# A change to a kernel

A Trainium2 kernel in Tile. Each change is traced through the code before it is run; then its result is given, and at the end why.

## The inputs

From the reference program:

~~~python
D_MODEL = 1024
BATCH = 1
SEQ = 256
DEPTH = 1
N_META = 16
GROUP_SIZE = 16
SSM_WIDTH = D_MODEL
N_GROUPS = SSM_WIDTH // GROUP_SIZE
STATE = 64
DT_MIN = 0.001
DT_MAX = 0.1
HEAD_DIM = 64
N_Q_HEADS = D_MODEL // HEAD_DIM
N_KV_HEADS = 2
GQA = N_Q_HEADS // N_KV_HEADS
Q_WIDTH = N_Q_HEADS * HEAD_DIM
KV_WIDTH = N_KV_HEADS * HEAD_DIM
WINDOW = 128
ATTN_BLOCK = 128
ROT_DIM = HEAD_DIM // 4
ROPE_THETA = 500000.0
IN_WIDTH = SSM_WIDTH + Q_WIDTH + 2 * KV_WIDTH + 2 * D_MODEL
N_EXPERTS = 32
TOP_K = 4
D_FF = D_MODEL
SWIGLU_LIMIT = 7.0
SWIGLU_ALPHA = 1.702
EXPERT_BLOCK = 128
RMS_EPS = 1e-5
NEG_INF = -1e30
kernel_name = "hybrid_s5_swa_moe_block"
~~~

The reference program's inputs, by name, type and shape:

~~~text
x: float32 [1, 256, 1024]
meta_tokens: float32 [16, 1024]
norm_mix: float32 [1, 1024]
w_in: float32 [1, 1024, 4352]
ssm_lam_re: float32 [1, 64, 64]
ssm_lam_im: float32 [1, 64, 64]
ssm_log_dt: float32 [1, 64]
ssm_b_re: float32 [1, 64, 64, 16]
ssm_b_im: float32 [1, 64, 64, 16]
ssm_c_re: float32 [1, 64, 16, 64]
ssm_c_im: float32 [1, 64, 16, 64]
ssm_d: float32 [1, 64, 16]
w_glu: float32 [1, 1024, 1024]
b_glu: float32 [1, 1024]
attn_sinks: float32 [1, 16]
w_br_ssm: float32 [1, 1024, 1024]
w_br_attn: float32 [1, 1024, 1024]
w_out: float32 [1, 1024, 1024]
norm_ffn: float32 [1, 1024]
w_router: float32 [1, 1024, 32]
b_router: float32 [1, 32]
w_gate_up: float32 [1, 32, 1024, 2048]
b_gate_up: float32 [1, 32, 2048]
w_down: float32 [1, 32, 1024, 1024]
b_down: float32 [1, 32, 1024]
norm_final: float32 [1024]
~~~

## The kernel

This version passes the check below. Parts that the changes do not touch are left out, as marked.

~~~python
import math
from contextlib import ExitStack
import ml_dtypes
import numpy as np
import concourse.bass as bass
import concourse.tile as tile
from concourse import mybir
from concourse.bass import ds
from concourse._compat import with_exitstack
F32 = mybir.dt.float32
F32R = mybir.dt.float32r
BF = mybir.dt.bfloat16
# ... lines 13 to 15 left out
OP = mybir.AluOpType
AX = mybir.AxisListType
D = 1024
NM = 16
NT = 256
L = NM + NT
E = 32
TS = 64
LIMIT = 7.0
ALPHA = 1.702
EPS = 1e-5
# ... lines 27 to 29 left out
AW = 8 * 272 + 768 + 2048
# ... lines 31 to 37 left out
def _constants():
# ... lines 39 to 46 left out
    for q0, nq, nk in QTILE:
        q, k = NM + q0 + (t[:, None] % nq), np.arange(nk)[None, :]
        ok = (k < NM) | ((k <= q) & (q - k < 128))
        mask.append(np.where(ok, 0.0, NEG))
# ... lines 51 to 58 left out
    c["iota64"] = np.broadcast_to(np.arange(1, 65, dtype=f), (128, 64))
    c["iota32"] = np.broadcast_to(np.arange(32, dtype=f), (128, 32))
    return {"consts": np.concatenate([c[n] for n, _ in _CONST], axis=1),
# ... lines 62 to 85 stand in the diff
        return sl.ap, sl
    def done(self, sl):
        if sl.keep:
            self.free.append(sl)
            self.pump()
    def retire(self, sl):
        sl.keep = False
        if sl in self.free:
            self.free.remove(sl)
    def idle(self, sl):
        return sl not in self.held[self.used:]
class Arena:
    def __init__(self, pool, n, name):
        self.t = pool.tile([128, n], F32, name=name)
    def __call__(self, o, *shape):
        n = int(np.prod(shape))
        v = self.t[:, o:o + n]
        if len(shape) > 1:
            ax = " ".join(f"a{i}" for i in range(len(shape)))
            v = v.rearrange(f"p ({ax}) -> p {ax}", **{f"a{i}": d for i, d in enumerate(shape)})
        return v
@with_exitstack
def hybrid_block(ctx: ExitStack, tc: tile.TileContext, x, meta, norm_mix, w_in, lam_re, lam_im, log_dt,
                 b_re, b_im, c_re, c_im, d_skip, w_glu, b_glu, sinks, w_br_ssm, w_br_attn, w_out,
                 norm_ffn, w_router, b_router, w_gate_up, b_gate_up, w_down, b_down, norm_final,
                 consts, constsb, out, n_exp=E):
    nc = tc.nc
    ctx.enter_context(tc.manual_schedule())
    V, S, T, G = nc.vector, nc.scalar, nc.tensor, nc.gpsimd
    def pool(name, bufs=1, **kw):
# ... lines 116 to 119 left out
    _, cp = pool("consts")
    ctx.push(_)
    U_ = 2048
    NB = 5
    _, rp = pool("ring")
    ctx.push(_)
    r0 = Arena(rp, NB * U_, "r0")
    ring = Ring(nc.sync)
    _, dp = pool("scratch", space=bass.MemoryType.DRAM)
    ctx.push(_)
    ph, ps = pool("psum", space=bass.MemoryType.PSUM)
    def cols(src, c0, n=256):
# ... lines 132 to 134 left out
    for i in [0, 1, 2, 3] + [8] + [4, 5, 6, 7] + list(range(9, 17)):
        ring.add(cols(w_in, 256 * i))
    for i in range(4):
        ring.add(cols(w_glu[0], 256 * i))
    for i in range(4):
        ring.add(cols(w_br_ssm[0], 256 * i))
    for i in range(4):
        parts = []
        for par in range(2):
            ap = w_br_attn[0][512 * par:512 * par + 512, 256 * i:256 * i + 256].rearrange("(c p) n -> p c n", p=64)
            parts.append((lambda t, par=par: t[64 * par:64 * par + 64].rearrange("p (k n) -> p k n", n=256), ap))
# ... lines 146 to 166 stand in the diff
    _, pA = pool("mixer")
    ctx.push(_)
    aA = Arena(pA, AW, "aA")
# ... lines 170 to 172 left out
    G.memset(zb, 0.0)
    warm = cp.tile([128, 1], F32, name="warm")
    G.memset(warm, 0.0)
    S.activation(warm, warm, AF.Exp)
    nhalf = cp.tile([128, 1], F32, name="nhalf")
    G.memset(nhalf, -0.5)
    xt = cp.tile([128, 2, D], F32, name="xt")
# ... lines 180 to 182 left out
    xm = uTf[:, :D]
    xs = x[0].rearrange("(t p) d -> p t d", p=128)
    nc.sync.dma_start(out=ct[:, :128], in_=consts[:, :128])
    nc.sync.dma_start(out=xt[:, 0], in_=xs[:, 0])
# ... lines 187 to 192 stand in the diff
    G.dma_start(out=lamt[:, 0], in_=lam_re[0].rearrange("(j a) p -> j (a p)", a=2))
    G.dma_start(out=lamt[:, 1], in_=lam_im[0].rearrange("(j a) p -> j (a p)", a=2))
    ldt = p_s.tile([32, 2], F32, name="ldt")
    G.dma_start(out=ldt, in_=log_dt[0].rearrange("(j a) -> j a", a=2))
    cv, o = {}, 0
    for n, wd in _CONST:
        cv[n] = ct[:, o:o + wd]
# ... lines 200 to 208 stand in the diff
    for i, a in enumerate((b_re, b_im)):
        nc.sync.dma_start(out=bct[i], in_=a[0].rearrange("(j a) p h -> (a p) j h", a=2))
    e0 = r0(U_ * 3, 2 * U_)
    for i, a in enumerate((c_re, c_im)):
        t = e0[:32, 2048 * i:2048 * i + 2048]
        for par in range(2):
# ... lines 215 to 221 stand in the diff
        G.tensor_tensor(r[:n], ms[:n], nhalf[:n], op=OP.pow)
        return r
    def bank(tag, name, bufs):
        return ps.tile([128, 512], F32, tag=tag, name=name, bufs=bufs)
    def mm_bank():
        return bank("mm", "pu", 2)
    def tr_bank():
        return bank("tr", "pt", 2)
    def bank2():
        return ps.tile([128, 2, 512], F32, tag="sc", name="sc", bufs=2)
    def keep_clock(out, w, x_, n):
        for _ in range(n):
# ... lines 234 to 249 left out
    hnT = aA(0, 8, L)
    hn = [pK.tile([128, 8 * L], F32R, tag="pa", name=n, bufs=2).rearrange("p (k n) -> p k n", k=8) for n in ("hnh", "hnl")]
    def turn(pt, k, tiles=(0, 1, 2)):
        for i in tiles:
            _, n, c = spans[i]
            T.transpose(pt[:, c:c + n], srcs[i][:n, 128 * k:128 * k + 128], ident[:n, :n])
    banks = []
    for _ in range(2):
        b2 = bank2()
        banks += [b2[:, 0], b2[:, 1]]
    banks += [mm_bank(), tr_bank()]
    for k in range(6):
# ... lines 262 to 269 stand in the diff
    for i, n, c in (spans[2], spans[0], spans[1]):
        T.matmul(aux[:, 64 + c:64 + c + n], r[i][:n].to_broadcast([n, 128]), ident[:n, :n], start=True, stop=True)
    rbc = p_s.tile([128, L], F32, name="rbc")
    S.activation(rbc, aux[:, 64:64 + L], AF.Copy)
    def norm(k):
        V.scalar_tensor_tensor(hnT[:, k], banks[k][:, :L], nmix[:, k:k + 1], rbc, op0=OP.mult, op1=OP.mult)
    G.tensor_copy(lamt[:, 2].rearrange("j (a p) -> j a p", a=2), ldt[:, :, None].to_broadcast([32, 2, 64]))
    for i in range(3):
        T.transpose(aux[:, 64 + L + 32 * i:64 + L + 32 * i + 32], lamt[:, i], ident[:32, :32])
    for k in range(6):
        norm(k)
        S.activation(hn[0][:, k], hnT[:, k], AF.Copy)
    lam = p_s.tile([128, 3, 32], F32, name="lam")
    V.tensor_copy(lam, aux[:, 64 + L:160 + L].rearrange("p (c j) -> p c j", c=3))
    V.tensor_scalar(bglu, bglu, 0.5, None, op0=OP.mult)
    U, wt, pus = [], {}, {}
    ud = dp.tile([D, 4, PADJ + NJ], F32, name="ud")
    kt = aA(8 * L, 3, 128)
# ... lines 288 to 294 stand in the diff
        return w.rearrange("p (k n) -> p k n", n=256), sl
    def take(key, h):
        if h == 0:
            wt[key] = unit()
        return wt[key]
    def load_U(i):
        ut = p_s.tile([128, 16, NJ], F32, tag="U", name="U", bufs=4)
# ... lines 302 to 305 left out
        U.append(ut)
    class Early:
# ... lines 308 to 320 left out
        def used(self):
# ... lines 322 to 326 left out
        def products(self):
            if self.kind == "q":
                if self.h == 0:
                    pus[self.i] = mm_bank().rearrange("p (t n) -> p t n", t=2)
                pu = pus[self.i]
                pairs = ((hn[0], self.a), (hn[1], self.a), (hn[0], self.b)) if self.split else ((hnT, self.v),)
# ... lines 333 to 340 left out
            else:
                c = NM if self.kind == "gate" else 0
                self.pu = pu = mm_bank()[:, :L - c]
                pairs = ((self.a, hn[0]), (self.a, hn[1]), (self.b, hn[0])) if self.split else ((self.v, hnT),)
# ... lines 345 to 369 left out
    def step(n, eng=None, fill=None):
# ... lines 371 to 373 left out
        for _ in fill or ():
            for _ in range(3):
                next(pr, None)
        for _ in pr:
# ... lines 378 to 383 left out
    for k, _ in enumerate(early[0].products()):
# ... lines 385 to 391 left out
    G.memset(uT[:, :, :, 0:PADJ], 0.0)
    early[0].after()
    for k in range(0, 8, 2):
        V.tensor_tensor(hn[1][:, k:k + 2], hnT[:, k:k + 2], hn[0][:, k:k + 2].bitcast(F32), op=OP.subtract)
    early[2].hi()
    snk = cp.tile([128, 20], F32, name="snk")
    G.dma_start(out=snk[:, :16], in_=bass.AP(tensor=sinks.tensor, offset=sinks.offset, ap=[[0, 128], [1, 16]]))
    for c in range(4):
        G.dma_start(out=snk[32 * c:32 * c + 32, 16:], in_=bass.AP(tensor=sinks.tensor, offset=sinks.offset + c,
                                                                 ap=[[0, 32], [4, 4]]))
    cb = cp.tile([128, 384], BF, name="cb")
    G.dma_start(out=cb, in_=constsb[:, MASKW:])
# ... lines 404 to 410 stand in the diff
            self.q = []
        def __getattr__(self, op):
            return lambda *a, **kw: self.q.append(lambda: getattr(V, op)(*a, **kw))
# ... lines 414 to 418 left out
    def tmp(name, shape=None):
        return p_s.tile([128] + list(shape or [32]), F32, name=name)
    MAGIC = 12582912.0
    def exp_precise(dst, src, nm):
# ... lines 423 to 434 left out
        notes.scalar_tensor_tensor(dst, q, 1.0, ni.bitcast(F32), op0=OP.add, op1=OP.mult)
# ... lines 436 to 469 left out
        eng.tensor_tensor(dr, ar, br, op=OP.mult)
        eng.tensor_tensor(t1, ai, bi, op=OP.mult)
        eng.tensor_tensor(di, ar, bi, op=OP.mult)
        eng.tensor_tensor(t2, ai, br, op=OP.mult)
        eng.tensor_tensor(dr, dr, t1, op=OP.subtract)
        eng.tensor_tensor(di, di, t2, op=OP.add)
# ... lines 476 to 510 left out
    def turn_bc(i):
        pb = tr_bank()
# ... lines 513 to 525 left out
    G.dma_start(out=maskb, in_=constsb[:, :MASKW])
    bd = e0[:, 2048:].rearrange("p (a b c) -> p a b c", a=2, b=32)
    def turn_kv():
        for j, dst, tiles in ((0, kt, spans), (1, vt, [(i, n, c) for i, (c, n) in enumerate(KTILE)])):
# ... lines 530 to 538 left out
    def turned(ch):
        wb = WB.pop(ch)
        wbT = p_s.tile([128, 2, 4, 128], F32, tag="wbT", name="wbT", bufs=2)
        for ri in range(2):
            pt = ps.tile([128, 4, 128], F32, tag="tr", name="pt", bufs=2)
            for j in range(4):
                T.transpose(pt[:, j], wb[:, ri, j].rearrange("p k h -> p (k h)"), ident)
            S.activation(wbT[:, ri], pt, AF.Copy)
        if ch + WBN < 8:
            WB[ch + WBN] = state_weights(ch + WBN)
        return wbT
# ... lines 550 to 557 left out
    for ch in range(8):
# ... lines 559 to 563 left out
        pu = bank2()
# ... lines 565 to 571 left out
        for j2 in range(2):
            j0 = 4 * ch + 2 * j2
            S.activation(st[:, :, j0:j0 + 2], pu[:, j2, :4 * NJ].rearrange("p (j r t) -> p r j t", j=2, r=2), AF.Copy)
        if ch == 5:
            for par in range(2):
                S.activation(bd[64 * par:64 * par + 64, :, :, 16 * par:16 * par + 16], bb[64 * par:64 * par + 64], AF.Copy)
# ... lines 578 to 580 left out
    for i in range(2):
        S.activation(rec_ps[:, 32 * i:32 * i + 32], pw[:, 0, 8], AF.Copy)
        S.activation(rec_ps[:, 64 + 32 * i:96 + 32 * i], pw[:, 1, 8], AF.Copy, scale=1 - 2.0 * i)
    pw4 = pS.tile([128, 2, 4, 32], F32, name="pw4")
# ... lines 585 to 592 stand in the diff
    zT = Z(0, 8, NT)
    def rotate(v, n, i, nh):
        c = rope[:n, i, 0][:, None, :].to_broadcast([n, nh, 8])
# ... lines 596 to 598 left out
        for dst, a, b, op in ((r[0], x1, c, OP.mult), (r[1], x2, s, OP.mult), (r[2], x2, c, OP.mult),
                              (r[3], x1, s, OP.mult), (x1, r[0], r[1], OP.subtract), (x2, r[2], r[3], OP.add)):
            G.tensor_tensor(dst, a, b, op=op)
    def recurrence():
        sv = st.rearrange("p r j t -> p (r j) t")
# ... lines 604 to 621 left out
        for dst, a, b, op in ((cc[:, 0], c_re_, pr, OP.mult), (t1, c_im_, pi, OP.mult), (cc[:, 1], c_re_, pi, OP.mult),
                              (t2, c_im_, pr, OP.mult), (cc[:, 0], cc[:, 0], t1, OP.subtract),
                              (cc[:, 1], cc[:, 1], t2, OP.add)):
# ... lines 625 to 631 left out
        for _ in range(beside[n]):
# ... lines 633 to 636 left out
    for _ in rec:
        pass
# ... lines 639 to 643 left out
    for half in range(2):
        pk = tr_bank()[:, :384].rearrange("p (m n) -> p m n", m=4)
        for j in range(16 * half, 16 * half + 16):
            c0 = 32 * (j % 4)
            for ri in range(2):
# ... lines 649 to 655 stand in the diff
    qT = X(0, 8, NT)
    G.memset(kT[64:, 0], 0.0)
    G.memset(kT[:64, 1], 0.0)
    def turn_qk():
        pt = tr_bank()
        for i, n, c in spans:
            T.transpose(pt[:, c:c + n], kt[:n, i], ident[:n, :n])
        for par in range(2):
            S.activation(kT[64 * par:64 * par + 64, par], pt[64 * par:64 * par + 64, :L], AF.Copy)
        for i in range(2):
            for h in range(2):
                pt = tr_bank().rearrange("p (c n) -> p c n", c=4)
                for c in range(4):
                    T.transpose(pt[:, c], qt[:, i, 128 * (4 * h + c):128 * (4 * h + c) + 128], ident)
                S.activation(qT[:, 4 * h:4 * h + 4, 128 * i:128 * i + 128], pt, AF.Copy)
    mT = X(0, 8, NT)
    pools = {}
    act = {"n": [t[:, :, NM:] for t in hn]}
    def act_pair(name):
        if name in "sm":
# ... lines 676 to 682 stand in the diff
        def hi(self):
            w, sl = take((self.kind, self.i), self.h)
            h = self.h
            v = w[:, 4 * h:4 * h + 4] if self.kind == "out" else w[:, :, 128 * h:128 * h + 128]
            sh = [128, 4, 256] if self.kind == "out" else [128, 8, 128]
            if self.n < 2:
                self.a, self.b = (b[:, self.n].rearrange("p (k n) -> p k n", k=8) for b in wbuf)
# ... lines 690 to 699 stand in the diff
            if self.kind == "out":
                if self.h == 0:
                    pus[self.i] = bank2()
                pu = pus[self.i]
                hi, lo = act["m"]
                for t in range(2):
                    ts = slice(128 * t, 128 * t + 128)
                    for k4 in range(4):
                        k = 4 * self.h + k4
                        T.matmul(pu[:, t, :256], hi[:, k, ts], self.a[:, k4], start=(k == 0), stop=False)
                        T.matmul(pu[:, t, :256], hi[:, k, ts], self.b[:, k4], start=False, stop=False)
                        T.matmul(pu[:, t, :256], lo[:, k, ts], self.a[:, k4], start=False, stop=(k == 7))
# ... lines 712 to 718 left out
        def e1(self):
# ... lines 720 to 722 left out
            elif self.kind == "glu":
                self.x = pools["pa"].tile([128, NT], F32, tag="sg", name="sg", bufs=2)
                S.activation(self.x, self.pu, AF.Tanh, scale=0.25, bias=bglu[:, m:m + 1])
        def e2(self):
            m = self.m
            if self.kind == "glu":
                V.scalar_tensor_tensor(self.x, self.x, 1.0, zT[:, m], op0=OP.add, op1=OP.mult)
            elif self.kind == "ssm":
                V.scalar_tensor_tensor(mT[:, m], gt[0][:, m], 1.0, self.pu, op0=OP.add, op1=OP.mult)
            elif self.kind == "attn":
                mx = pools["pa"].tile([128, NT], F32, tag="sg", name="mx", bufs=2)
                V.scalar_tensor_tensor(mx, gt[1][:, m], 1.0, self.pu, op0=OP.add, op1=OP.mult)
                V.scalar_tensor_tensor(mT[:, m], mT[:, m], 0.25, mx, op0=OP.mult, op1=OP.add)
# ... lines 736 to 742 stand in the diff
            elif self.kind == "out" and self.h:
                cs_ = slice(256 * self.i, 256 * self.i + 256)
                for t in range(2):
                    sq = pools["pa"].tile([128, NT], F32, tag="sg", name="sq", bufs=2)
                    S.activation(sq, xt[:, t, cs_], AF.Square, accum_out=sqp[:, t, self.i:self.i + 1])
        def e4(self):
            if self.kind in ("glu", "attn"):
                hi, lo = act[{"glu": "s", "attn": "m"}[self.kind]]
                V.tensor_tensor(lo[:, self.m], self.x, hi[:, self.m].bitcast(F32), op=OP.subtract)
        def turn_out(self):
            if self.kind == "out" and self.h:
# ... lines 754 to 800 left out
    for m in range(0, 8, 2):
        py = bank2()
# ... lines 803 to 825 left out
        for x_ in late:
            next(x_, None)
        late.append(gelu())
        if m < 6:
            next(late[-1])
    turn_qk()
    nc.sync.dma_start(out=bf[:, :512], in_=b_gate_up[0].rearrange("e (q n) -> (e q) n", q=4))
# ... lines 833 to 841 stand in the diff
    ha, pools["pa"] = pool("attn")
    pa = pools["pa"]
    late_ = pL.tile([128, U_], F32, name="late_")
    aT = aA(8 * L + 768, 8, NT)
# ... lines 846 to 850 left out
    PT = (Sc, W2)
    st_ = {}
    def scores(n):
# ... lines 854 to 859 left out
        sv = sc[:p, 0].rearrange("p (c n) -> p c n", c=4) if i == 0 else sc[:p, :, :nk]
# ... lines 861 to 869 left out
    def maxima(n):
        i, par, hs_ = steps[n]
        sv, pe, sm = st_[n]
# ... lines 873 to 878 left out
    def exps(n):
        sv, pe, sm = st_[n]
# ... lines 881 to 884 left out
        _, pe, sm = st_[n]
# ... lines 886 to 895 left out
        _, nq, nk = QTILE[i]
# ... lines 897 to 909 left out
    def values(n):
# ... lines 911 to 915 left out
        for kk in range(len(pr[0])):
            for par in range(2):
                kn = KTILE[kk][1]
                T.matmul(po[64 * par:64 * par + 64], vt[:kn, kk, 64 * par:64 * par + 64], pr[par][kk],
                         start=(kk == 0), stop=(kk == len(pr[0]) - 1), tile_position=(0, 64 * par),
# ... lines 921 to 923 left out
    for q in range(4):
        cuts.setdefault(4 + q // 2, []).append(("z", 2 * q, zT[:, 2 * q:2 * q + 2]))
        cuts.setdefault(19 + q // 2, []).append(("a", 2 * q, aT[:, 2 * q:2 * q + 2]))
# ... lines 927 to 933 stand in the diff
            act_pair(names[n])
        if n < N:
# ... lines 936 to 942 left out
        if n < 2:
            next(late[-1], None)
# ... lines 945 to 950 left out
        for nm, k, src in cuts.get(n, []):
# ... lines 952 to 958 left out
        for nm, k, src in cuts.get(n, []):
# ... lines 960 to 974 left out
            at(-2).logits()
        if n == 8:
# ... lines 977 to 995 stand in the diff
    ctx.push(_)
    ring.slots([pK.tile([128, 8 * L], F32, tag="pa", name="ws", bufs=2)[:, :U_], pX.tile([128, U_], F32, name="wx")])
    xes = [xw[:, 1024 * i:1024 * i + 1024].rearrange("p (k n) -> p k n", k=8) for i in range(2)]
    ring.retire(s_acc)
    ring.retire(s_y)
    acc = aA(0, 2, D)
# ... lines 1002 to 1005 left out
    slot = cp.tile([128, 2, E], F32, name="slot")
# ... lines 1007 to 1009 left out
    V.tensor_reduce(ms, sqp, axis=AX.X, op=OP.add)
    V.tensor_scalar(ms, ms, 1.0 / D, EPS, op0=OP.mult, op1=OP.add)
    G.tensor_tensor(rs2, ms, nhalf.to_broadcast([128, 2]), op=OP.pow)
# ... lines 1013 to 1033 left out
    hm, pm = pool("moe")
    hp2, pq = pool("psum2", space=bass.MemoryType.PSUM)
    def bank(tag, name):
        return pq.tile([128, 512], F32, tag=tag, name=name, bufs=2)
    selrow = lambda e: sel3[:, e:e + 1].to_broadcast([96, TS])
    def gate_up_bias(selr):
        pgu = (bank("g", "pgt"), bank("u", "pup"))
        for i, p_ in enumerate(pgu):
            for hf in range(2):
                c = D * i + 512 * hf
                T.matmul(p_[64 * hf:64 * hf + 64], selr, b3[:, c:c + 512], start=True, stop=False,
                         tile_position=(0, 64 * hf), skip_group_check=True)
# ... lines 1046 to 1065 left out
    def gather(xe, oh, n):
        for k in range(0, 8, 2):
            pg = bank("t", "pg")[:, :2 * n].rearrange("p (k n) -> p k n", k=2)
# ... lines 1069 to 1073 left out
    def gates_T(gT, a, ga, b=None, gb=None):
# ... lines 1075 to 1082 left out
        for hf in range(2):
# ... lines 1084 to 1086 left out
    def gate_up(xk, wk, pgu, mid=None):
        pg, pu = pgu
        for k in range(8):
            rhs, fin = wk(k)
            lhs = xk(k)
            for c, p_ in ((0, pg), (D, pu)):
                for hf in range(2):
                    T.matmul(p_[64 * hf:64 * hf + 64], lhs, rhs[:, c + 512 * hf:c + 512 * hf + 512],
                             start=False, stop=(k == 7), tile_position=(0, 64 * hf), skip_group_check=True)
            if fin:
                fin()
            if mid:
# ... lines 1099 to 1108 stand in the diff
        pt = bank("t", "pt").rearrange("p (q n) -> p q n", q=4)
        for q in range(4):
            T.transpose(pt[:, q], hid[:, 128 * q:128 * q + 128], ident)
# ... lines 1112 to 1119 stand in the diff
                rhs, fin = wc(c)
                lhs = hT_[:, c % 4, 64 * (c // 4):64 * (c // 4) + 64]
            else:
# ... lines 1123 to 1134 stand in the diff
            for hf in range(2):
                pc = bank("y", "pc")
                T.matmul(pc, gT[:, hf, t], y[:, hf], start=True, stop=True)
                cs_ = slice(512 * hf, 512 * hf + 512)
                V.tensor_tensor(acc[:, t, cs_], (acc if started else xt)[:, t, cs_], pc, op=OP.add)
                if then:
                    then(t, hf)
        started.append(1)
    XE, GT, HID, Y = {}, {}, {}, {}
    slot_col = lambda e: (lambda t: slot[:, t, e:e + 1])
    gate_col = lambda e: (lambda t: gate[:, t, e:e + 1])
    def gates_of(e0, n):
        gT = pm.tile([128, 2, 2, 128], F32, tag="gT", name="gT", bufs=3)
        gates_T(gT, *((slot_col(e0), gate_col(e0), slot_col(e0 + 1), gate_col(e0 + 1))[:2 * n]))
        GT[e0] = gT
# ... lines 1150 to 1160 left out
    def ring_w(_):
        w, sl = ring.get()
        return w, lambda: ring.done(sl)
    def ring_d(last):
        cur = {}
        def wc(c):
            if c % 2 == 0 or (last and c == 7):
                cur["w"], cur["s"] = ring.get()
            half = c % 2 if not (last and c == 7) else 0
            fin = (lambda sl=cur["s"]: ring.done(sl)) if c % 2 or (last and c == 6) else None
            return cur["w"][:, D * half:D * half + D], fin
        return wc
# ... lines 1173 to 1194 stand in the diff
    next(pend)
    ov = out[0].rearrange("(t p) d -> p t d", p=128)
    ssf = cp.tile([128, 2, 2], F32, name="ssf")
    rsf = cp.tile([128, 2], F32, name="rsf")
# ... lines 1199 to 1220 stand in the diff
            if e == 0:
# ... lines 1222 to 1237 stand in the diff
            pl = bank("t", "pl")
            T.matmul(pl[:, :E], trib[:, 128:], sel[:, 0], start=True, stop=False)
            T.matmul(pl[:, :E], trib[:, 128:], sel[:, 1], start=False, stop=True)
            V.tensor_copy(cnt, pl[:, :E])
# ... lines 1242 to 1250 stand in the diff
            with tc.If(ce > TS):
                col = pm.tile([128, 4], F32, name="col")
                for t in range(2):
                    V.tensor_copy(col[:, t:t + 1], slot[:, t, ds(ei, 1)])
                    V.tensor_copy(col[:, 2 + t:3 + t], gate[:, t, ds(ei, 1)])
                srow = pm.tile([96, TS], BF, name="srow")
                V.tensor_copy(srow, sel3[:, ds(ei, 1)].to_broadcast([96, TS]))
                for b in range(1, NT // TS):
                    V.tensor_scalar(col[:, 0:2], col[:, 0:2], float(TS), None, op0=OP.subtract)
                    s_col, g_col = (lambda t: col[:, t:t + 1]), (lambda t: col[:, 2 + t:3 + t])
                    oh4 = aA(8 * L + 384, 2, 2, TS)[:, :, 0]
                    one_hot(oh4, s_col, rs_col)
                    xe = xes[0][:, :, :TS]
                    for _ in gather(xe, oh4, TS):
# ... lines 1265 to 1279 stand in the diff
                    down(hid_T(hid), wc, srow, ys[0], 0)
                    combine(gT, ys[0])
        nf = nf_banks()
        for t in range(2):
            for hf in range(2):
                squares(t, hf)
        last(nf)
# ... lines 1287 to 1294 left out
def kernel(**inputs):
# ... lines 1296 to 1301 left out
    for name in _INS + ["consts", "constsb"]:
# ... lines 1303 to 1305 left out
        args.append(nc.dram_tensor(f"in_{name}_dram", a.shape, mybir.dt.from_np(a.dtype), kind="ExternalInput").ap())
    for i, (shape, dtype) in enumerate(_OUTS):
        dt = mybir.dt.from_np(np.dtype(dtype))
        args.append(nc.dram_tensor(f"out_{i}_dram", shape, dt, kind="ExternalOutput").ap())
# ... lines 1310 to 1313 left out
~~~

## The check

Each version is built for the chip and then run in the instruction-level simulator with its race detector on. The run must end, and the outputs must be finite and agree with the reference within bounds. A version can fail by a data race, a semaphore race, a deadlock, NaN or inf, wrong values, a read of memory that it has not written, or a refusal by the build. The simulator fills memory that was never written with NaN and refuses most reads of bytes that still belong to an earlier tile. Tile gives a tile its slot at its first write; tiles of one tag take their slots in the order in which the code first writes them, while other ready work may be reordered; a deadlock over slots is found when the kernel is built. The race detector takes semaphore waits and drains, with what follows from them, as order. Queue order serves between TensorE's matmuls and transposes, except in the row-tile case below; on another engine it does not order a compute instruction's write after an earlier compute instruction's read, whatever the distance. It also counts as data races, when nothing orders them, two engines on one PSUM bank and 32-partition quadrant, reads included; two matmuls from different row tiles of one tiling mode into one bank and quadrant; and two Pool instructions in which different Q7 cores both read or both write the same 16 partitions, the cores being counted from each operand's start partition. A wait on an engine's compute instruction covers its earlier compute instructions. Most reads of SBUF or PSUM bytes last written under another tensor's name are refused, padding included.

## Change 1, to the kernel above

~~~diff
--- before.py
+++ after.py
@@ -62,24 +62,60 @@
             "constsb": np.concatenate([c[n] for n, _ in _CONSTB], axis=1).astype(ml_dtypes.bfloat16)}
 class Slot:
     def __init__(self, ap):
-        self.ap, self.keep = ap, True
+        self.ap, self.keep, self.mate, self.pair, self.first = ap, True, None, None, False
 class Ring:
     def __init__(self, eng):
         self.eng = eng
-        self.todo, self.held, self.free, self.used = [], [], [], 0
+        self.todo, self.held, self.free, self.used, self.half = [], [], [], 0, None
     def add(self, parts):
-        self.todo.append(parts)
+        self.todo.append((parts, None))
+    def add_two(self, whole, halves):
+        self.todo.append((whole, halves))
     def slots(self, aps):
         new = [Slot(a) for a in aps]
         self.free += new
         self.pump()
         return new
+    def pairs(self, aps):
+        for a in aps:
+            self.join(a, *(Slot(a[:, 2048 * i:2048 * i + 2048]) for i in range(2)))
+            self.free += [self.last.mate, self.last]
+        self.pump()
+    def join(self, ap, a, b):
+        a.mate, b.mate, a.pair, b.pair, a.first = b, a, ap, ap, True
+        self.last = b
+    def load(self, sl, parts):
+        self.free.remove(sl)
+        for dst, src in parts:
+            self.eng.dma_start(out=dst(sl.ap), in_=src)
+        self.held.append(sl)
     def pump(self):
-        while self.free and len(self.held) < len(self.todo):
-            sl = self.free.pop(0)
-            for dst, src in self.todo[len(self.held)]:
-                self.eng.dma_start(out=dst(sl.ap), in_=src)
-            self.held.append(sl)
+        while self.free and (self.half or self.todo):
+            alone = [sl for sl in self.free if sl.mate is None]
+            if self.half:
+                if not alone:
+                    return
+                self.load(alone[0], self.half)
+                self.half = None
+                continue
+            parts, halves = self.todo[0]
+            if halves is None:
+                split = [sl for sl in self.free if sl.mate not in self.free]
+                self.load((alone or split or self.free)[0], parts)
+            else:
+                both = [sl for sl in self.free if sl.first and sl.mate in self.free]
+                if both:
+                    sl = both[0]
+                    self.eng.dma_start(out=sl.pair, in_=parts)
+                    for x in (sl, sl.mate):
+                        self.free.remove(x)
+                        self.held.append(x)
+                elif alone:
+                    self.load(alone[0], halves[0])
+                    self.half = halves[1]
+                else:
+                    return
+            self.todo.pop(0)
     def get(self):
         sl = self.held[self.used]
         self.used += 1
@@ -146,21 +182,26 @@
         ring.add(parts)
     for i in range(4):
         ring.add(cols(w_out[0], 256 * i))
-    def gu_unit(e, k):
-        return [(lambda t: t, w_gate_up[0, e, 128 * k:128 * k + 128, :])]
+    def gu_unit(e, q):
+        src = w_gate_up[0, e, 256 * q:256 * q + 256, :].rearrange("(p c) n -> p c n", c=2)
+        return (src.rearrange("p c n -> p (c n)"), [[(lambda t: t, src[:, c])] for c in range(2)])
     def dn_unit(e, q):
-        ap = w_down[0, e, 256 * q:256 * q + 256, :].rearrange("(c p) n -> p c n", p=128)
-        return [(lambda t: t.rearrange("p (c n) -> p c n", c=2), ap)]
+        src = w_down[0, e, 512 * q:512 * q + 512, :].rearrange("(p c) n -> p c n", c=4)
+        return (src.rearrange("p c n -> p (c n)"),
+                [[(lambda t: t, src[:, 2 * c:2 * c + 2].rearrange("p c n -> p (c n)"))] for c in range(2)])
     def dn_half(e, c):
-        return [(lambda t: t[:, :D], w_down[0, e, 128 * c:128 * c + 128, :])]
+        src = w_down[0, e, 512:, :].rearrange("(p c) n -> p c n", c=4)
+        return [(lambda t: t[:, :D], src[:, c])]
     for e in range(n_exp + 1):
         if e < n_exp:
-            for k in range(8):
-                ring.add(gu_unit(e, k))
+            for q in range(4):
+                ring.add_two(*gu_unit(e, q))
         if e:
-            for q in range(3 if e == n_exp else 4):
-                ring.add(dn_unit(e - 1, q))
-    for c in (6, 7):
+            ring.add_two(*dn_unit(e - 1, 0))
+            if e < n_exp:
+                ring.add_two(*dn_unit(e - 1, 1))
+    ring.add(dn_unit(n_exp - 1, 1)[1][0])
+    for c in (2, 3):
         ring.add(dn_half(n_exp - 1, c))
     _, pK = pool("kept")
     ctx.push(_)
@@ -187,6 +228,8 @@
     nc.sync.dma_start(out=xm[:NM], in_=meta)
     nc.sync.dma_start(out=xt[:, 1], in_=xs[:, 1])
     rows = aA(8 * L, 128)
+    nf4 = aA(8 * L + 512, 256)[:4]
+    nc.sync.dma_start(out=nf4, in_=norm_ffn.rearrange("l (k n) -> (l k) n", n=256))
     for i, a in enumerate((norm_mix, d_skip.rearrange("l g h -> l (g h)"), norm_ffn, b_glu)):
         nc.sync.dma_start(out=rows[8 * i:8 * i + 8], in_=a.rearrange("l (k p) -> (l k) p", p=128))
     lamt = aA(8 * L + 128, 3, 128)[:32]
@@ -200,9 +243,13 @@
         o += wd
     ident = cv["ident"]
     rope = cv["rope"].rearrange("p (t c f) -> p t c f", t=3, c=2)
-    r0_slots = ring.slots([r0(0, U_)])
+    def r0_slot(i):
+        r0_slots.extend(ring.slots([r0(U_ * i, U_)]))
+        r0_slots[-1].n = i
+    r0_slots = []
+    r0_slot(0)
     nc.sync.dma_start(out=ct[:, 128:], in_=consts[:, 128:])
-    r0_slots += ring.slots([r0(U_, U_)])
+    r0_slot(1)
     st = pS.tile([128, 2, 32, NJ], F32, name="st")
     raw = []
     bct = [p_s.tile([128, 32, 16], F32, name=f"bc{i}") for i in range(2)]
@@ -215,7 +262,7 @@
             nc.sync.dma_start(out=t.rearrange("j (h a p) -> j h a p", h=16, a=2)[:, :, par],
                               in_=a[0].rearrange("(j a) h p -> j a h p", a=2)[:, par])
         raw.append(t)
-    r0_slots += ring.slots([r0(U_ * 2, U_)])
+    r0_slot(2)
     def rstd_of(ms, n):
         r = cp.tile([128, 1], F32, tag="rstd", name="rstd", bufs=3)
         V.tensor_scalar(ms[:n], ms[:n], 1.0 / D, EPS, op0=OP.mult, op1=OP.add)
@@ -262,8 +309,11 @@
         turn(banks[k], k, (0,))
     aux = tr_bank()
     T.transpose(aux[:, 0:32], rows[:32], ident[:32, :32])
+    for c in range(2):
+        T.transpose(aux[:, 32 + 4 * c:36 + 4 * c], nf4.rearrange("k (p c) -> k c p", c=2)[:, c], ident[:4, :4])
     vecs = cp.tile([128, 32], F32, name="vecs")
     V.tensor_copy(vecs, aux[:, 0:32])
+    V.tensor_copy(vecs[:, 16:24].rearrange("p (q c) -> p q c", c=2), aux[:, 32:40].rearrange("p (c q) -> p q c", c=2))
     nmix, dsk, nffn, bglu = (vecs[:, 8 * i:8 * i + 8] for i in range(4))
     for k in range(6):
         turn(banks[k], k, (2, 1))
@@ -288,7 +338,8 @@
     vt = aA(8 * L + 384, 3, 128)
     qt = aA(8 * L + 768, 2, D)
     kvT = aA(8 * L + 768, 2, L)
-    wbuf = [pK.tile([128, 2, 8 * 128], F32R, tag="pb", name=n, bufs=2) for n in ("wh", "wl")]
+    pb = pK.tile([128, 2, U_], F32R, tag="pb", name="w", bufs=1)
+    wbuf = [pb[:, i].rearrange("p (a n) -> p a n", a=2) for i in range(2)]
     gt = []
     def unit():
         w, sl = ring.get()
@@ -404,7 +455,7 @@
     brt = cp.tile([128, E], F32, name="brt")
     G.dma_start(out=brt, in_=bass.AP(tensor=b_router.tensor, offset=b_router.offset, ap=[[0, 128], [1, E]]))
     wr = cp.tile([128, 8, E], F32, name="wr")
-    G.dma_start(out=wr, in_=w_router[0].rearrange("(k p) e -> p k e", p=128))
+    G.dma_start(out=wr.rearrange("p (q c) e -> p q c e", c=2), in_=w_router[0].rearrange("(q p c) e -> p q c e", p=128, c=2))
     identb, trib = cb[:, :128], cb[:, 128:]
     class Notes:
         def __init__(self):
@@ -585,8 +636,9 @@
     S.activation(pw4, pw[:, :, 0:4], AF.Copy)
     close(hs)
     hb, pB = pool("late", side="right")
-    gt.append(pB.tile([128, 8, NT], F32, name="gt0"))
-    Z, Sc, X = (Arena(pB, U_, n) for n in ("Z", "Sc", "X"))
+    b4 = [Arena(pB, 2 * U_, n) for n in ("ZSc", "gtX")]
+    Z, Sc, X = (lambda o, *sh, a=a, o0=o0: a(o0 + o, *sh) for a, o0 in ((b4[0], 0), (b4[0], U_), (b4[1], U_)))
+    gt.append(b4[1](0, 8, NT))
     hc, pC = pool("outw", side="right")
     cw = pC.tile([128, 32, 2, 4, 32], F32, name="cw")
     rt = X(1024, 4, 16, 8)
@@ -649,7 +701,7 @@
                 T.matmul(pk[c0:c0 + 32, j // 4 % 4], bd[:, ri, j], cw[:, j, ri, 0:3],
                          start=(ri == 0), stop=(ri == 1), tile_position=(0, c0))
         S.activation(k0[:, 4 * half:4 * half + 4], pk, AF.Copy)
-    r0_slots += ring.slots([r0(4 * U_, U_)])
+    r0_slot(4)
     snk8 = cp.tile([128, 20], F32, name="snk8")
     G.tensor_scalar(snk8, snk, 8.0, None, op0=OP.mult)
     kT = e0[:, :2 * L].rearrange("p (a n) -> p a n", a=2)
@@ -676,7 +728,8 @@
             act[name] = [pK.tile([128, 8 * L], F32R, tag="pa", name=name + p, bufs=2)[:, :8 * NT].rearrange(
                 "p (k n) -> p k n", k=8) for p in "hl"]
         else:
-            act[name] = [pK.tile([128, 8, NT], F32R, tag="pb", name=name + p, bufs=2) for p in "hl"]
+            pb = pK.tile([128, 2, U_], F32R, tag="pb", name=name, bufs=1)
+            act[name] = [pb[:, i].rearrange("p (k n) -> p k n", k=8) for i in range(2)]
     class Block:
         def __init__(self, n, kind, m):
             self.n, self.kind, self.m, self.i, self.h = n, kind, m, m // 2, m % 2
@@ -690,10 +743,12 @@
             else:
                 self.a = pools["pa"].tile(sh, F32R, tag="wh", name="wh", bufs=3)
                 self.b = pools["pa"].tile(sh, F32R, tag="wl", name="wl", bufs=2)
-            self.v = v
-            S.activation(self.a, v, AF.Copy)
+            self.v, self.p = v, lambda t: t
+            if self.kind == "out":
+                self.v, self.p = v.rearrange("p k (n c) -> p k c n", c=2), lambda t: t.rearrange("p k (c n) -> p k c n", c=2)
+            S.activation(self.p(self.a), self.v, AF.Copy)
         def lo(self, eng=V):
-            eng.tensor_tensor(self.b, self.v, self.a.bitcast(F32), op=OP.subtract)
+            eng.tensor_tensor(self.p(self.b), self.v, self.p(self.a.bitcast(F32)), op=OP.subtract)
             if self.h:
                 ring.done(wt.pop((self.kind, self.i))[1])
         def mm(self):
@@ -736,7 +791,12 @@
                 self.x = mT[:, m]
             elif self.kind == "out" and self.h:
                 cs_ = slice(256 * self.i, 256 * self.i + 256)
-                V.scalar_tensor_tensor(xt[:, :, cs_], pus[self.i][:, :, :256], 0.5, xt[:, :, cs_], op0=OP.mult, op1=OP.add)
+                pu = pus[self.i][:, :, :256].rearrange("p t (c n) -> p t c n", c=2)
+                for c in range(2):
+                    V.scalar_tensor_tensor(pu[:, :, c], pu[:, :, c], 0.5,
+                                           xt[:, :, cs_].rearrange("p t (n c) -> p t c n", c=2)[:, :, c],
+                                           op0=OP.mult, op1=OP.add)
+                S.activation(xt[:, :, cs_], pus[self.i][:, :, :256], AF.Copy)
         def e3(self):
             if self.kind in ("glu", "attn"):
                 S.activation(act[{"glu": "s", "attn": "m"}[self.kind]][0][:, self.m], self.x, AF.Copy)
@@ -833,9 +893,9 @@
     nc.sync.dma_start(out=bf[:, 512:], in_=b_down[0].rearrange("e (q n) -> (e q) n", q=4))
     close(hc)
     hd, pD = pool("turns", side="right")
-    gt.append(pD.tile([128, 8, NT], F32, name="gt1"))
-    Q, Y0 = Arena(pD, U_, "Q"), Arena(pD, U_, "Y0")
-    W2 = Arena(pD, U_, "W2")
+    d4 = [Arena(pD, 2 * U_, n) for n in ("QY", "Wgt")]
+    W2 = d4[1]
+    gt.append(W2(U_, 8, NT))
     close(hS)
     _, pL = pool("probs")
     ctx.push(_)
@@ -927,7 +987,7 @@
     names = {4: "z", 8: "s", 19: "a", 24: "m"}
     hT = aA(8 * L, 2, NT)
     sqp = pa.tile([128, 2, 4], F32, name="sqp")
-    ring.slots([Q(0, U_), Y0(0, U_)])
+    ring.pairs([d4[0](0, 2 * U_)])
     for n in range(B + 2):
         at = lambda d: blocks[n + d] if 0 <= n + d < B else None
         if n in names:
@@ -977,19 +1037,19 @@
             s_acc = ring.slots([aA(0, U_)])[0]
         if n == N + 1:
             s_y = ring.slots([late_])[0]
-            ring.slots([a(0, U_) for a in (Sc, W2)])
-            r0_slots += ring.slots([r0(3 * U_, U_)])
+            r0_slot(3)
         if n == 17:
-            ring.slots([Z(0, U_)])
+            ring.pairs([b4[0](0, 2 * U_)])
         if n == 22:
             ring.slots([aA(8 * L + 768, U_)])
         if n == 24:
-            ring.slots([gt[0].rearrange("p a n -> p (a n)")])
+            for i in range(0, 4, 2):
+                ring.join(r0(U_ * i, 2 * U_), *(next(sl for sl in r0_slots if sl.n == i + j) for j in range(2)))
+            ring.pump()
         if n == 32:
             pl = [mm_bank(), mm_bank()]
         if n == 33:
-            ring.slots([gt[1].rearrange("p a n -> p (a n)"), X(0, U_)]
-                       + [pK.tile([128, U_], F32, tag="pb", name="ws", bufs=2) for _ in range(2)])
+            ring.pairs([a(0, 2 * U_) for a in (W2, b4[1])] + [pK.tile([128, 2 * U_], F32, tag="pb", name="ws2", bufs=1)])
     close(ha)
     xw = pK.tile([128, 8 * L], F32, tag="pa", name="xw", bufs=2)
     _, pX = pool("more")
@@ -1099,10 +1159,12 @@
                 mid(k)
         g = pm.tile([128, 512], F32, tag="gs", name="gs", bufs=2)
         s = pm.tile([128, 512], F32, tag="sgm", name="sgm", bufs=1)
-        V.tensor_scalar(g, pg, LIMIT, None, op0=OP.min)
+        turned = lambda t: t.rearrange("p (n c) -> p c n", c=4)
+        gv, sv = (t.rearrange("p (c n) -> p c n", c=4) for t in (g, s))
+        V.tensor_scalar(gv, turned(pg), LIMIT, None, op0=OP.min)
         S.activation(s, g, AF.Sigmoid, scale=ALPHA)
         V.tensor_tensor(g, g, s, op=OP.mult)
-        V.tensor_scalar(s, pu, LIMIT, -LIMIT, op0=OP.min, op1=OP.max)
+        V.tensor_scalar(sv, turned(pu), LIMIT, -LIMIT, op0=OP.min, op1=OP.max)
         V.scalar_tensor_tensor(g, s, 1.0, g, op0=OP.add, op1=OP.mult)
         return g
     def hid_T(hid):
@@ -1112,8 +1174,12 @@
         hT_ = pm.tile([128, 4, 128], F32, tag="hT", name="hT", bufs=2)
         S.activation(hT_, pt, AF.Copy)
         return hT_
-    def down(hT_, wc, selr, y, odd):
-        py = bank("y", "py")
+    cols2 = lambda t: t.rearrange("p (q n c) -> p q c n", q=2, c=2)
+    rows2 = lambda t: t.rearrange("p (q c n) -> p q c n", q=2, c=2)
+    def down(hT_, wc, selr, y, odd, mid=None, two=False):
+        py = [bank("y", "py")] * 2
+        if two:
+            py[1] = bank("t", "py")
         for c in range(-1, 8):
             fin = None
             if c >= 0:
@@ -1123,12 +1189,26 @@
                 lhs, rhs = selr, b3[:, 2 * D:]
             for pp in range(2):
                 hf = 1 - pp if odd else pp
-                T.matmul(py[64 * pp:64 * pp + 64], lhs, rhs[:, 512 * hf:512 * hf + 512],
+                T.matmul(py[pp][64 * pp:64 * pp + 64], lhs, rhs[:, 512 * hf:512 * hf + 512],
                          start=(c == -1), stop=(c == 7), tile_position=(0, 64 * pp), skip_group_check=True)
             if fin:
                 fin()
-        S.activation(y[:64, odd], py[:64], AF.Copy)
-        V.tensor_copy(y[64:, 1 - odd], py[64:])
+            if mid:
+                mid(c)
+        S.activation(rows2(y[:64, odd]), cols2(py[0][:64]), AF.Copy)
+        V.tensor_copy(rows2(y[64:, 1 - odd]), cols2(py[1][64:]))
+    def combine_one(gT, y, b, then=None):
+        for t in range(2):
+            pcs = [bank("y", "pc"), bank("t", "pc")]
+            for hf in range(2):
+                r = slice(64, 128) if hf != b else slice(0, 64)
+                T.matmul(pcs[hf], gT[r, hf, t], y[r, hf], start=True, stop=True, tile_position=(r.start, 0))
+            for hf in range(2):
+                cs_ = slice(512 * hf, 512 * hf + 512)
+                V.tensor_tensor(acc[:, t, cs_], acc[:, t, cs_], pcs[hf], op=OP.add)
+            if then:
+                then(t)
+            yield
     started = []
     def combine(gT, y, then=None):
         for t in range(2):
@@ -1173,22 +1253,29 @@
     def nf_banks():
         nf = [bank("g", "nf"), bank("u", "nf")]
         for hf in range(2):
-            T.matmul(nf[hf], cv["ones"][0:1], nfr[0:1, 512 * hf:512 * hf + 512], start=True, stop=True)
+            T.matmul(rows2(nf[hf]), cv["ones"][32 * hf:32 * hf + 1], cols2(nfr[32 * hf:32 * hf + 1]), start=True, stop=True)
         return nf
     def squares(t, hf):
         sq = pm.tile([128, 512], F32, tag="gs", name="sq", bufs=2)
         S.activation(sq, acc[:, t, 512 * hf:512 * hf + 512], AF.Square, scale=1.0 / 32, accum_out=ssf[:, t, hf:hf + 1])
+    def root(t):
+        V.tensor_scalar(ssf[:, t, 0:1], ssf[:, t, 0:1], EPS, ssf[:, t, 1:2], op0=OP.add, op1=OP.add)
+        G.tensor_tensor(rsf[:, t:t + 1], ssf[:, t, 0:1], nhalf, op=OP.pow)
+    def weigh(t, nf):
+        V.tensor_tensor(spare[t][:, :512], acc[:, t, :512], nf[0], op=OP.mult)
+    def scale(t, nf):
+        o = spare[t][:, D:]
+        S.activation(cols2(o[:, :512]), rows2(spare[t][:, :512]), AF.Copy, scale=rsf[:, t:t + 1])
+        for q in range(2):
+            V.scalar_tensor_tensor(cols2(o[:, 512:])[:, q], rows2(acc[:, t, 512:])[:, q], rsf[:, t:t + 1],
+                                   rows2(nf[1])[:, q], op0=OP.mult, op1=OP.mult)
+        (S if t else nc.sync).dma_start(out=ov[:, t, :512], in_=o[:, :512])
+        nc.sync.dma_start(out=ov[:, t, 512:], in_=o[:, 512:])
     def last(nf):
         for t in range(2):
-            o = spare[t]
-            V.tensor_scalar(ssf[:, t, 0:1], ssf[:, t, 0:1], EPS, ssf[:, t, 1:2], op0=OP.add, op1=OP.add)
-            G.tensor_tensor(rsf[:, t:t + 1], ssf[:, t, 0:1], nhalf, op=OP.pow)
-            for h in range(2):
-                V.tensor_tensor(o[:, 512 * h:512 * h + 512], acc[:, t, 512 * h:512 * h + 512], nf[h], op=OP.mult)
-            S.activation(o[:, D:D + 512], o[:, :512], AF.Copy, scale=rsf[:, t:t + 1])
-            V.tensor_scalar(o[:, D + 512:], o[:, 512:D], rsf[:, t:t + 1], None, op0=OP.mult)
-            for h in range(2):
-                nc.sync.dma_start(out=ov[:, t, 512 * h:512 * h + 512], in_=o[:, D + 512 * h:D + 512 * h + 512])
+            root(t)
+            weigh(t, nf)
+            scale(t, nf)
     groups = {e: min(2, n_exp - e) for e in range(0, n_exp, 2)}
     pend = group(0, groups[0])
     next(pend)
@@ -1199,22 +1286,23 @@
     cnt = cp.tile([128, E], I32, name="cnt")
     cmax = cp.tile([128, 1], F32, name="cmax")
     imax = cp.tile([128, 1], I32, name="imax")
-    more = None
+    more, nf = None, []
     for e in range(n_exp + 1):
         f = e - 1
         if e == n_exp - 1:
-            sl = next(sl for sl in ring.free if sl not in r0_slots)
-            ring.free.remove(sl)
-            nfr = sl.ap
-            S.dma_start(out=nfr[0:1, :D], in_=norm_final.rearrange("(o d) -> o d", o=1))
+            nfr = pm.tile([128, 512], F32, tag="gT", name="nfr", bufs=3)
+            for hf in range(2):
+                S.dma_start(out=nfr[32 * hf:32 * hf + 1], in_=norm_final[512 * hf:512 * hf + 512].rearrange("(o d) -> o d", o=1))
         if e < n_exp:
             if e + 1 in groups:
                 pend = group(e + 1, groups[e + 1])
             def mid(k):
                 if k == 2 and f >= 0:
                     HID[f] = hid_T(HID[f])
-                if k == 4 and e >= 3 and e % 2:
+                if k == (1 if e == n_exp - 1 else 4) and e >= 3 and e % 2:
                     combine(GT.pop(e - 3), Y.pop(e - 3))
+                if k == 4 and e == n_exp - 1:
+                    nf.extend(nf_banks())
                 if k in (0, 3, 5, 6, 7) or e == 0:
                     next(pend, None)
             HID[e] = gate_up(lambda k: XE[e][:, k], ring_w, gate_up_bias(selrow(e)) if e else bias0, mid)
@@ -1222,16 +1310,22 @@
                 for _ in pend:
                     pass
         else:
-            HID[f] = hid_T(HID[f])
             spare = [sl.ap for sl in ring.free if sl not in r0_slots]
-            nf = nf_banks()
+            assert len(spare) > 1
         if f >= 0:
             if f % 2 == 0:
                 assert ring.idle(s_y) or f
                 Y[f] = ys[f // 2 % 2]
                 if f == n_exp - 1:
                     V.memset(Y[f], 0.0)
-            down(HID.pop(f), ring_d(f == n_exp - 1), selrow(f), Y[f - f % 2], f % 2)
+            def mid_d(c):
+                if e == n_exp - 1 and c == 3:
+                    HID[e] = hid_T(HID[e])
+                if e == n_exp and c in (1, 3):
+                    next(one, None)
+            if e == n_exp:
+                one = combine_one(GT[f - 1], Y[f - 1], 0)
+            down(HID.pop(f), ring_d(f == n_exp - 1), selrow(f), Y[f - f % 2], f % 2, mid_d, f == n_exp - 1)
             for _ in pend if e % 2 else ():
                 pass
         if e == min(n_exp, 8):
@@ -1242,9 +1336,22 @@
             V.tensor_reduce(cmax, pl[:, :E], axis=AX.X, op=OP.max)
             V.tensor_copy(imax, cmax)
             more = nc.values_load(imax[0:1, 0:1], min_val=0, max_val=NT)
-    for e in sorted(GT):
-        combine(GT.pop(e), Y.pop(e), squares if not GT else None)
-    last(nf)
+    def sums(t):
+        if t == 0:
+            return
+        for tt in range(2):
+            for hf in range(2):
+                squares(tt, hf)
+        root(0)
+        for tt in range(2):
+            weigh(tt, nf)
+        root(1)
+        for tt in range(2):
+            scale(tt, nf)
+    assert list(GT) == [n_exp - 2]
+    for _ in combine_one(GT.pop(n_exp - 2), Y.pop(n_exp - 2), 1, sums):
+        pass
+    gT = pm.tile([128, 2, 2, 128], F32, tag="gT", name="gT", bufs=3)
     with tc.If(more > TS):
         with tc.For_i(0, E, 1) as ei:
             ce = nc.values_load(cnt[0:1, ds(ei, 1)], min_val=0, max_val=NT)
@@ -1265,15 +1372,16 @@
                         pass
                     def wk(k):
                         w = r0(U_ * (k % NB), U_)
-                        nc.sync.dma_start(out=w, in_=w_gate_up[0, ds(ei, 1), 128 * k:128 * k + 128, :].rearrange(
-                            "a p n -> p (a n)"))
+                        q = k // 2
+                        nc.sync.dma_start(out=w, in_=w_gate_up[0, ds(ei, 1), 256 * q:256 * q + 256, :].rearrange(
+                            "a (p c) n -> p (a c) n", c=2)[:, k % 2])
                         return w, None
                     def wc(c):
                         w = r0(U_ * (c % NB), D)
-                        nc.sync.dma_start(out=w, in_=w_down[0, ds(ei, 1), 128 * c:128 * c + 128, :].rearrange(
-                            "a p n -> p (a n)"))
+                        q = c // 4
+                        nc.sync.dma_start(out=w, in_=w_down[0, ds(ei, 1), 512 * q:512 * q + 512, :].rearrange(
+                            "a (p c) n -> p (a c) n", c=4)[:, c % 4])
                         return w, None
-                    gT = pm.tile([128, 2, 2, 128], F32, tag="gT", name="gT", bufs=3)
                     gates_T(gT, s_col, g_col)
                     hid = gate_up(lambda k: xe[:, k], wk, gate_up_bias(srow))
                     V.memset(ys[0], 0.0)
~~~

### Trace

1. The hunks in order.
- `Slot`/`Ring`: mates, `pairs`, `join`, two-slot loads, rewritten `pump`.
- `gu_unit`, `dn_unit`, `dn_half`: rows interleaved, "(p c)", c=2 and c=4.
- `nf4`: DMA into aA columns 2688:2944, partitions 0:4.
- `r0_slot(i)` records `.n`.
- Two transposes into `aux[:, 32:40]`; `vecs[:, 16:24]` rewritten.
- Tag "pb": one tile, bufs=1, in three places.
- `wr` loaded as "(q p c)".
- `b4`, `d4`: paired arenas replace Z, Sc, X, Q, Y0, W2, gt.
- `hi`/`lo`: "out" columns permuted; `e2` works in PSUM, ScalarE copies to `xt`.
- Slot donations at n = N+1, 17, 24, 33.
- `gate_up`: `turned`; `down`: `two`, `cols2`/`rows2`; new `combine_one`.
- `nf_banks`, `root`, `weigh`, `scale`; `nfr` takes tag "gT".
- Main loop reorders `hid_T`, `combine`, `nf_banks`; `sums`; `gT` moves outside `tc.If`; `wk`, `wc`.

2. Input-side layout. Does position q·256+c·128+n mean feature q·256+2n+c everywhere? `hi` copies `v` "(n c)" into `a` "(c n)", so pu position c·128+n is column 2n+c. `e2` adds the same view of `xt`, then writes `xt[:, :, cs_]` in permuted order, once per i (h=1). Chunk k=2q+c, partition p is feature 256q+2p+c. `gu_unit` half c gives row 256q+2p+c; the whole load gives "(c n)" over two adjacent 2048-column slots, held first then mate. `wr` "(q p c)" agrees. `nf4[k=q]` viewed "k c p", transposed, gives aux[p, 32+4c+q]; the copy maps it to vecs 16+2q+c. `wk` uses q=k//2, c=k%2. All five agree. The lines that use `nffn` are left out.

3. `nf4` and `e2` legality. `rows` is 2176:2304, `lamt` 2304:2688, `nf4` 2688:2944: disjoint. `aux` columns 32:40 lie between 0:32 and 64 onward. The later `vt` (2560:2944) overwrites it in the same tile `aA`, after the transposes read it. In `e2`, the VectorE instruction has one PSUM tensor input and fp32 output; the Trainium skill, "PSUM — Partial Sum Buffer", allows one PSUM input and 4-byte writes. The ScalarE copy reads what both instructions wrote in `pus[i]`, a tracked dependence; its write of `xt` follows their reads through that same wait.

4. Hidden layout. `gv` position c·128+n takes pg column 4n+c. `hid` partitions 64·hf hold features 512·hf onward. `hid_T` block q gives feature 512hf+4p+q at column 64hf+token. `down` chunk c uses `hT_[:, c%4, 64*(c//4)...]`: feature 512(c//4)+4p+c%4. `dn_unit` q, slot 0 holds c4=0,1, slot 1 holds 2,3; `ring_d` takes slot c//2, half c%2. For the last expert: pair (c 0–3), `[1][0]` (4,5), `dn_half` 2,3 (6,7), matching get at 0,2,4,6,7. `wc` in the overflow path agrees.

5. Output side. `rows2(y)` from `cols2(py)` permutes within each 256 block, as `acc` is. The `nf` matmul writes `rows2(nf)` from `cols2(nfr)`, row tile 0 into bank "g", row tile 32 into bank "u": separate tiles. `scale` inverts the permutation; `spare[t][:, :512]` and `o = spare[t][:, D:]` are disjoint. `nfr` rows 0 and 32 are the only rows written and read. Whether `cv["ones"]` row 32 is ones lies in left-out lines; `ct` has 128 partitions.

6. Ring order. Does `held` still follow consumption order? Each branch appends in todo order, and a pending `half` blocks everything until loaded. The get order at trip e is gu(e) then dn(e−1), as added. Could a `get` outrun `held`? A stall needs a pending half with no lone slot coming back. Lone slots kept after the retirements: r0 slot 4, aA(8L+768), two "ws", "wx". Consuming the first half frees a lone slot through `done`, unless retired; `s_acc` and `s_y` retire while five others remain and pairs are all consumed before a stalled item. After n=24 the singles still queued are few. `join` at n=24 needs `.n` 0–3; slot 3 comes at N+1, which must be below 24; N is left out, and the cuts at 19 for `aT` point to N under 19.

7. Donation timing. Sc was donated at N+1, Z at 17; the pair waits for 17. W2 now waits for 33 with gt1; gt0 with X at 33. All are later than or equal to before, so no DMA overwrites data sooner. Fewer slots circulate between N+1 and 33: r0, d4 pair, acc, y. A block holds one unit across two steps, far under that count.

8. Tag "pb", bufs=1. Order: "w", then the `act_pair` tiles, then "ws2". With bufs=2 in hi/lo pairs, each pair also displaced the previous pair, so lifetimes were already disjoint. The new wait is for both halves' release before the hi write; lo halves were read by the same matmul groups. Size 16 KiB in both versions.

9. Tag "gT", bufs=3. At e=31 `nfr` is written with GT[28] and GT[30] live: three slots. GT[26] was released at e=29. `e+1=32` has no group. The final `gT` is first written inside the `If`, after GT[30] is consumed; `nfr` stays live for the second `nf_banks`. At most two live then. Size 2 KiB each, no growth.

10. PSUM tags, bufs=2. At e=31, k=4, `nf_banks` takes "g" and "u" while pgu(31) holds one each; pgu(30) was released by its own epilogue. No later g/u tile comes until the overflow path, after `scale` reads `nf`. At e=32, `down` holds y#1 and t#1. At c=1 `combine_one` takes y#2, t#2; at c=3 the next pair needs those released by the VectorE adds, which do not depend on `py`. No cycle. `hid_T(HID[31])` at e=31, c=3 takes "t" and "hT" beside hT(30): two slots.

11. `combine_one` rows. Even expert (odd=0) wrote `y[:64, 0]` and `y[64:, 1]`; b=0 reads rows 0:64 for hf 0, 64:128 for hf 1. Odd wrote `y[:64,1]`, `y[64:,0]`; b=1 reads those. Same rows of `gT` as the full combine. In each pair the two row tiles write a "y" and a "t" tile, not one bank. `pcs[0]` and `py[0]` are distinct live tiles. `acc` is started, as combine(28) ran at k=1. `down` with `two` evacuates from separate banks. Both `next(one)` calls cover t=0,1.

12. `sums` and `spare`. `sums(1)` runs after all adds; `root(t)` precedes `scale(t)`. `spare` is taken at e=32 with todo drained, so free slots get no further loads; pair halves are 2048 wide. With about 19 slots and 5 held, `len(spare) > 1` holds. The `S.dma_start` store is HWDGE, legal per the Trainium skill, "DMA: Bandwidth & Descriptors". The overflow path rewrites `ov` from the sync queue after the `If` boundary, on the tracked output.

13. Weighing. No step reached a failure. The riskiest new access is the row-tiled matmul pair in `combine_one` during the open `py` accumulation, closed by `pcs = [bank("y", "pc"), bank("t", "pc")]`. Open points rest on left-out lines: N, consumers of `xt`, and `group`'s use of "t". The forecast is a pass.

Verdict before the run: it passes the check (chance of passing: 66 in 100).

### Result

The version passed the check. It also gave the right result on a Trainium2 chip.

## Why change 1 passed

A near version deadlocked:

~~~text
DeadlockException: Deadlock detected!
Tile gT_7328 (needed by I-7267, BassTileLoopBlock from kernel.py::1354) is waiting for a slot of tag 'gT' (without tag= or offset=, a tile's tag is its name) of pool 'moe' (bufs=3); only 1 of that tag's slots is held (by nfr_7097), but this control-flow block can't start until as many are free as its body uses.
If the tiles on a line above must be live at the same time, raise bufs= for their tag or give some of them another tag.
  line 1417, in kernel: with _tile.TileContext(nc) as tc:
~~~

From that version to this one:

~~~diff
--- before.py
+++ after.py
@@ -339,5 +339,5 @@
     qt = aA(8 * L + 768, 2, D)
     kvT = aA(8 * L + 768, 2, L)
-    pb = pK.tile([128, 2, U_], F32R, name="pb")
+    pb = pK.tile([128, 2, U_], F32R, tag="pb", name="w", bufs=1)
     wbuf = [pb[:, i].rearrange("p (a n) -> p a n", a=2) for i in range(2)]
     gt = []
@@ -729,4 +729,5 @@
                 "p (k n) -> p k n", k=8) for p in "hl"]
         else:
+            pb = pK.tile([128, 2, U_], F32R, tag="pb", name=name, bufs=1)
             act[name] = [pb[:, i].rearrange("p (k n) -> p k n", k=8) for i in range(2)]
     class Block:
@@ -1049,5 +1050,5 @@
             pl = [mm_bank(), mm_bank()]
         if n == 33:
-            ring.pairs([a(0, 2 * U_) for a in (W2, b4[1])] + [pb.rearrange("p a n -> p (a n)").bitcast(F32)])
+            ring.pairs([a(0, 2 * U_) for a in (W2, b4[1])] + [pK.tile([128, 2 * U_], F32, tag="pb", name="ws2", bufs=1)])
     close(ha)
     xw = pK.tile([128, 8 * L], F32, tag="pa", name="xw", bufs=2)
@@ -1351,4 +1352,5 @@
     for _ in combine_one(GT.pop(n_exp - 2), Y.pop(n_exp - 2), 1, sums):
         pass
+    gT = pm.tile([128, 2, 2, 128], F32, tag="gT", name="gT", bufs=3)
     with tc.If(more > TS):
         with tc.For_i(0, E, 1) as ei:
@@ -1381,5 +1383,4 @@
                             "a (p c) n -> p (a c) n", c=4)[:, c % 4])
                         return w, None
-                    gT = pm.tile([128, 2, 2, 128], F32, tag="gT", name="gT", bufs=3)
                     gates_T(gT, s_col, g_col)
                     hid = gate_up(lambda k: xe[:, k], wk, gate_up_bias(srow))
~~~

The tightest place is tag "gT" in pool "moe", which has three slots. The change adds `nfr = pm.tile([128, 512], F32, tag="gT", name="nfr", bufs=3)`. The second `nf = nf_banks()` inside `tc.If(more > TS)` reads `nfr`, so it holds one slot across the `For_i` loop and two stay free.

The near version made `gT` inside `for b in range(1, NT // TS):`. That loop has 256 // 64 − 1 = 3 trips, so the body used three "gT" tiles. The rule comes from the message, not from a skill page: a control-flow block "can't start until as many are free as its body uses". Three were needed, one was held by `nfr_7097`, and `gT_7328` waited for ever.

This version puts one `gT = pm.tile([128, 2, 2, 128], F32, tag="gT", name="gT", bufs=3)` before `with tc.If(more > TS):`. All three trips rewrite that tile, so the tag carries `nfr` and one `gT`. Each rewrite by `gates_T` is ordered after the reads in `combine(gT, ys[0])` by Tile's tracking.

The kernel before the change had the same line inside the loop. There `nfr` was a ring slot (`nfr = sl.ap`), so all three slots were free.

The trace in hindsight. Step 9 decided it: `nfr` and one `gT` on three slots. It did not state the message's rule for a control-flow block.

Step 12 is false in "about 19 slots"; the 5 held is right. The recount gives 20 slots: 5 of `r0`, 10 from pairs, aA(8L+768), the "pa" tile "ws", "wx", `s_acc`, `s_y`; 18 after two retire. `spare` draws on 13 outside `r0`.

Step 12 is also false in that the overflow path rewrites `ov` from the sync queue after the `If` boundary. That rewrite is inside the `If`, and `scale` issues the first half of t = 1 from ScalarE, by `(S if t else nc.sync).dma_start`.

Step 7's list of slots that circulate between N+1 and 33 is short: it leaves out the "ZSc" pair given at `n == 17` and aA(8L+768) given at `n == 22`.

Step 6 is false in "two "ws"" and "five others remain": the printed lines add one "ws" and one "wx", so four lone slots remain.

Steps 2, 5, 6 and 10 rested on left-out lines (`nffn` users, `cv["ones"]`, N, `group`). The pass, and the right result on the chip, settle them for these inputs.

To carry over. When a long-lived tile joins a tag that a `For_i` or `If` body also allocates from, count every tile of that tag in the unrolled body and add those held across the block. The sum must not exceed `bufs` when the body does not itself use the held tile, as here with `nfr` and the `For_i`.
